# A change to a kernel

A Trainium2 kernel in raw Bass. Each change is traced through the code before it is run; then its result is given, and at the end why.

## The inputs

From the reference program:

~~~python
D_MODEL = 1024
BATCH = 1
SEQ = 1024
DEPTH = 1
D_MIX = D_MODEL
D_POOL = D_MIX // 2
D_CONV = D_MIX - D_POOL
POOL_WINDOWS = (2, 4, 8, 16)
N_POOL_GROUPS = len(POOL_WINDOWS)
POOL_GROUP = D_POOL // N_POOL_GROUPS
CONV_WIDTH = 31
N_CONV_HEADS = 4
CONV_HEAD = D_CONV // N_CONV_HEADS
D_IN = D_POOL + 2 * D_CONV
N_GROUPS = 4
EXPERTS_PER_GROUP = 8
N_EXPERTS = N_GROUPS * EXPERTS_PER_GROUP
TOP_K_FINE = 2
D_EXPERT = D_MODEL // 2
MOE_BLOCK = 128
D_PLE = 256
LN_EPS = 1e-5
DN_ALPHA = (2 * DEPTH) ** 0.25
DN_BETA = (8 * DEPTH) ** -0.25
kernel_name = "hybrid_pool_conv_hmoe_deepnorm"
_drawn_inputs = setup_inputs
def setup_inputs(seed: int = 0) -> dict:
    key = jax.random.key(seed)
    k = jax.random.split(key, 26)
    f32 = jnp.float32
    nrm = lambda kk, shape, s: jax.random.normal(kk, shape, f32) * s
    L = DEPTH
    return {
        "x": nrm(k[0], (BATCH, SEQ, D_MODEL), 1.0),
        "p": nrm(k[1], (DEPTH, BATCH, SEQ, D_PLE), 1.0),
        "w_in": nrm(k[2], (L, D_MODEL, D_IN), D_MODEL ** -0.5),
        "w_pool_mix": nrm(k[3], (L, N_POOL_GROUPS, POOL_GROUP, POOL_GROUP), POOL_GROUP ** -0.5),
        "pool_scale": 1.0 + nrm(k[4], (L, D_POOL), 0.1),
        "w_dw": nrm(k[5], (L, CONV_WIDTH, D_CONV), CONV_WIDTH ** -0.5),
        "b_dw": nrm(k[6], (L, D_CONV), 0.01),
        "conv_ln_g": 1.0 + nrm(k[7], (L, D_CONV), 0.05),
        "conv_ln_b": nrm(k[8], (L, D_CONV), 0.01),
        "w_out": nrm(k[9], (L, D_MIX, D_MODEL), D_MIX ** -0.5 * DN_BETA),
        "ln1_g": 1.0 + nrm(k[10], (L, D_MODEL), 0.05),
        "ln1_b": nrm(k[11], (L, D_MODEL), 0.01),
        "w_coarse": nrm(k[12], (L, D_MODEL, N_GROUPS), D_MODEL ** -0.5),
        "b_coarse": nrm(k[13], (L, N_GROUPS), 0.01),
        "w_fine": nrm(k[14], (L, D_MODEL, N_EXPERTS), D_MODEL ** -0.5),
        "b_fine": nrm(k[15], (L, N_EXPERTS), 0.01),
        "w_gate": nrm(k[16], (L, N_EXPERTS, D_MODEL, D_EXPERT), D_MODEL ** -0.5),
        "w_up": nrm(k[17], (L, N_EXPERTS, D_MODEL, D_EXPERT), D_MODEL ** -0.5),
        "w_down": nrm(k[18], (L, N_EXPERTS, D_EXPERT, D_MODEL), D_EXPERT ** -0.5 * DN_BETA),
        "ln2_g": 1.0 + nrm(k[19], (L, D_MODEL), 0.05),
        "ln2_b": nrm(k[20], (L, D_MODEL), 0.01),
        "w_ple_proj": nrm(k[21], (L, D_PLE, D_MODEL), D_PLE ** -0.5 * DN_BETA),
        "w_ple_gate": nrm(k[22], (L, D_MODEL, D_MODEL), D_MODEL ** -0.5),
        "ln3_g": 1.0 + nrm(k[23], (L, D_MODEL), 0.05),
        "ln3_b": nrm(k[24], (L, D_MODEL), 0.01),
    }
def setup_inputs(seed=0):
    import zlib
    import numpy as np
    out = dict(_drawn_inputs(seed))
    spreads = {}
    factors = {'b_dw': 8.0,
     'conv_ln_g': 3.51,
     'conv_ln_b': 23.682,
     'ln1_b': 4.179,
     'b_coarse': 25.034,
     'b_fine': 25.139,
     'ln2_b': 6.087,
     'ln3_b': 5.698}
    for name, (base, spread) in spreads.items():
        noise = np.random.default_rng([zlib.crc32(name.encode()), seed]).standard_normal(out[name].shape)
        drawn = base * np.exp(spread * noise) if base else spread * noise
        out[name] = __import__('jax').numpy.asarray(drawn.astype(out[name].dtype))
    for name, factor in factors.items():
        out[name] = (out[name] * factor).astype(out[name].dtype)
    return out
~~~

## The kernel

This version passes the check below. Parts that the changes do not touch are left out, as marked.

~~~python
# ... lines 1 to 6 stand in the diff
                ln2_g, ln2_b, w_ple_proj, w_ple_gate, ln3_g, ln3_b, out, *debug):
    f32, f32r, i32 = mybir.dt.float32, mybir.dt.float32r, mybir.dt.int32
    ALU, ACT, AX = mybir.AluOpType, mybir.ActivationFunctionType, mybir.AxisListType
    ADD, SUB, MUL = ALU.add, ALU.subtract, ALU.mult
    _, S, D = x.shape
    TT = S // P
    KC = D // P
    HALF = S // 2
    DEPTH = p.shape[0]
    DP = p.shape[3]
    KP = DP // P
    NPG = w_pool_mix.shape[1]
    DPOOL = NPG * P
    DCONV = w_dw.shape[2]
    HEADS = DCONV // P
    TAPS = w_dw.shape[1]
    WINDOWS = [2 << g for g in range(NPG)]
    NG = w_coarse.shape[2]
    NE = w_fine.shape[2]
    EG = NE // NG
    NR = NG + NE
    FE = w_gate.shape[3]
    KF = FE // P
    KH = KC // 2
# ... lines 31 to 38 stand in the diff
    BIG = 8192.0
    NPRM = TAPS + 4
    PAD = TAPS - 1
    OTHER_TAPS = 7
    DVE_TAPS = TAPS - OTHER_TAPS
# ... lines 44 to 58 stand in the diff
            for n in shape[1:]:
                size *= n
            a = at(name, shape, dt, top[0])
            top[0] += (size + 31) // 32 * 32
# ... lines 63 to 68 stand in the diff
        prm = fix("prm", [P, HEADS, NPRM])
        wr = fix("wr", [P, KC, NR])
# ... lines 71 to 76 stand in the diff
        thr = fix("thr", [P, S // BT])
        rev4 = fix("rev4", [P, NG])
        rev8 = fix("rev8", [P, EG])
        rcnt = fix("rcnt", [P, WPAD])
        epsv = fix("epsv", [P, 1])
        onev = fix("onev", [P, NE])
        lg = fix("lg", [P, TT, NR])
        wts = fix("wts", [P, 2, TT])
        gtab = fix("gtab", [P, MAXB + 1], i32)
        stab = fix("stab", [P, MAXB], i32)
        bnd = fix("bnd", [P, NE + 1], i32)
        gidx = fix("gidx", [P, 1], i32)
        sidx = fix("sidx", [P, 1], i32)
        sidx_last = fix("sidx_last", [P, 1], i32)
        SCR = top[0]
        SCR_END = 229368
# ... lines 93 to 99 stand in the diff
        win3 = at("win3", [P, S], f32, P1 + 12288)
        wcs = [at(f"wcs{j}", [P, KC, P], f32, P2 + j * 4096) for j in range(3)]
        prod = [at(f"prod{b}", [P, S], f32, FIX + b * 4096) for b in range(3)]
        acc2 = at("acc2", [P, S], f32, FIX + 3 * 4096)
        yv = at("yv", [P, S], f32, FIX + 4 * 4096)
        sqr = at("sqr", [P, TT, P], f32, FIX + 5 * 4096)
        diag = at("diag", [P, TT, P], f32, FIX + 6 * 4096)
        wmix = at("wmix", [P, NPG, P], f32, P2 + 12288)
        rows = at("rows", [NPRM, DCONV], f32, P2 + 12288 + 2048)
        scr = [SCR]
        def scratch(name, shape, dt=f32):
# ... lines 111 to 115 left out
            if scr[0] > SCR_END:
                raise ValueError(name)
# ... lines 118 to 126 left out
        woh = at("woh", [P, KC, D], f32r, RING)
        wol = at("wol", [P, KC, D], f32r, RING + SLOT)
        wor = at("wor", [P, KC, D], f32, RING + SLOT)
        hb = [at(f"hb{b}", [P, D], f32, P2 + b * 4096) for b in range(2)]
        g1 = at("g1", [P, D], f32, P2 + 8192)
        b1 = at("b1", [P, D], f32, P2 + 12288)
# ... lines 133 to 136 left out
        vt1 = scratch("vt1", [P, D])
# ... lines 138 to 142 left out
        hblk = scratch("hblk", [P, D // 2])
        hTb = scratch("hTb", [P, KC // 2, 2, BT])
        sg = scratch("sg", [P, FE // 2])
        gact = scratch("gact", [P, FE // 2])
        aT = scratch("aT", [P, KF // 2, 2, BT])
# ... lines 148 to 153 stand in the diff
        base = scratch("base", [P, TT, NE])
        ohhi = scratch("ohhi", [P, 2 * TT, MAXB])
        ohlo = at("ohlo", [P, 2 * TT, P], f32, P2)
        ohab = at("ohab", [P, 2 * TT, 2, MAXB], f32, P2 + 8192)
        small = [RSCR + 2048 + 1024 + 1024 + 4096]
# ... lines 159 to 166 left out
        cd = tiny("cd", [P, TT, NG])
        ce = tiny("ce", [P, TT, NG])
        cs = tiny("cs", [P, TT])
        ohg = tiny("ohg", [P, TT, NG])
# ... lines 171 to 174 left out
        ex = tiny("ex", [P, TT])
        tpre = tiny("tpre", [P, TT + 1, NE])
        nbf = tiny("nbf", [P, NE])
        incl = tiny("incl", [P, NE])
        cmp16 = tiny("cmp16", [P, NE, S // BT])
# ... lines 180 to 200 stand in the diff
        pt = [scratch(f"pt{b}", [P, DP]) for b in range(2)]
        pTh = [scratch(f"pTh{b}", [P, KP, P], f32r) for b in range(2)]
        pTl = [scratch(f"pTl{b}", [P, KP, P], f32r) for b in range(2)]
        turn3 = scratch("turn3", [P, 1])
        st2 = scratch("st2", [P, 2, 6])
# ... lines 206 to 212 left out
        h_dram = nc.dram_tensor("h_dram", [2 * S, D // 2], f32, kind="Internal").ap()
        y_dram = nc.dram_tensor("y_dram", [4 * S, D // 2], f32, kind="Internal").ap()
        def sem(name):
            return ctx.enter_context(nc.semaphore(name))
        x_in = [sem(f"x_in{c}") for c in range(TT // 2)]
        x_again = [sem(f"x_again{c}") for c in range(2)]
# ... lines 219 to 251 left out
        conv_out = sem("conv_out")
# ... lines 253 to 257 left out
        ml_ready = sem("ml_ready")
        op_done = sem("op_done")
        v1_ready = sem("v1_ready")
        var1_ready = sem("var1_ready")
# ... lines 262 to 268 stand in the diff
        lg_ready = sem("lg_ready")
        crs_ready = sem("crs_ready")
        diag_ready = sem("diag_ready")
        inv_done = sem("inv_done")
        ln1_own = sem("ln1_own")
        ln2_own = sem("ln2_own")
# ... lines 275 to 285 left out
        part_in = [[sem(f"part_in{s}_{m}") for m in range(6)] for s in range(SLOTS)]
# ... lines 287 to 305 left out
        yp_in = [sem(f"yp_in{b}") for b in range(2)]
# ... lines 307 to 349 left out
        def _(sp):
            w_in_v = w_in[0].rearrange("(k q) n -> q k n", q=P)
            def chunk(j, i):
                sp.dma_start(wcs[j][:, :, :], w_in_v[:, :, bass.ds(chunk_col(j, i), P)]).then_inc(wc_in[j], 16)
            x_v = x[0].rearrange("(t q) d -> q t d", q=P)
            def load_x(c, done):
                sp.dma_start(xh[:, 2 * c:2 * c + 2, :], x_v[:, 2 * c:2 * c + 2, :]).then_inc(done, 16)
# ... lines 357 to 363 left out
            for i in range(1, HEADS):
# ... lines 365 to 367 left out
            sp.wait_ge(z_done[2], 2 * HEADS)
# ... lines 369 to 374 left out
            sp.wait_ge(conv_ready, HEADS)
            sp.dma_start(xh[:, 0:TT // 2, :], x_v[:, 0:TT // 2, :]).then_inc(x_again[0], 16)
            wg_v = w_gate[0].rearrange("(g e) (k q) f -> e g q k f", g=NG, q=P)
            wu_v = w_up[0].rearrange("(g e) (k q) f -> e g q k f", g=NG, q=P)
# ... lines 379 to 397 stand in the diff
            def store_h(t, b, at_least):
                if at_least == TT - 1:
# ... lines 400 to 406 stand in the diff
                sp.wait_ge(h_ready, t + 1)
                sp.dma_start(h_rows[bass.ds(t, 1), :, :].rearrange("a q n -> (a q) n"), hb[b][:, :]).then_inc(h_stored[b], 16)
# ... lines 409 to 418 stand in the diff
                for m in range(6):
                    if m == 0:
                        sp.wait_ge(gu_done, sp_end)
# ... lines 422 to 440 stand in the diff
                if c:
                    sp.wait_ge(ple_in, 16 * c)
                sp.dma_start(wgr[:, 2 * c:2 * c + 2, :], wpg_v[:, 2 * c:2 * c + 2, :]).then_inc(ple_in, 16)
            sp.dma_start(wpr[:, :, :], w_ple_proj[0].rearrange("(k q) n -> q k n", q=P)).then_inc(ple_in, 16)
            sp_all = sp.value_load(bnd[0:1, NE:NE + 1], min_val=NE, max_val=MAXB - 1)
# ... lines 446 to 451 stand in the diff
            def load_tile(t, b):
                sp.dma_start(yp[b][:, :, :].rearrange("q c n -> q (c n)"),
                             y_rows[bass.ds(t, 1), :, :].rearrange("a q n -> (a q) n")).then_inc(yp_in[b], 16)
                sp.dma_start(pt[b][:, :], p_rows[bass.ds(t, 1), :, :].rearrange("a q n -> (a q) n")).then_inc(pt_in[b], 16)
# ... lines 456 to 461 stand in the diff
                sp.dma_start(dst[:, :], bc_row(v)).then_inc(ln3_in, 16)
            for t in range(2, 4):
                sp.wait_ge(v2_ready, t - 1)
                sp.wait_ge(yt_done, t - 1)
                load_tile(t, t % 2)
            for t in range(TT):
# ... lines 468 to 472 left out
                sp.dma_start(out_rows[t, :, :], ob[t % 2][:, :]).then_inc(o_stored[t % 2], 16)
# ... lines 474 to 476 left out
        def _(pool):
# ... lines 478 to 485 left out
            for r, v in ((slice(0, TAPS), w_dw[0]), (slice(TAPS, TAPS + 1), b_dw), (slice(TAPS + 1, TAPS + 2), conv_ln_g),
                         (slice(TAPS + 2, TAPS + 3), conv_ln_b), (slice(TAPS + 3, TAPS + 4), pool_scale)):
                pool.dma_start(rows[r, :], v).then_inc(rows_in, 16)
            pool.dma_start(wmix[:, :, :], w_pool_mix[0].rearrange("g c d -> c g d")).then_inc(small_in, 16)
            pool.dma_start(wr[:, :, 0:NG], w_coarse[0].rearrange("(k q) n -> q k n", q=P)).then_inc(small_in, 16)
            pool.dma_start(wr[:, :, NG:NR], w_fine[0].rearrange("(k q) n -> q k n", q=P)).then_inc(small_in, 16)
            pool.dma_start(rbias[:, 0:NG], bc_row(b_coarse)).then_inc(small_in, 16)
            pool.dma_start(rbias[:, NG:NR], bc_row(b_fine)).then_inc(small_in, 16)
# ... lines 494 to 520 left out
            def windows(g):
                pool.wait_ge(up_ready, 2 * (g + 1))
                src, pad = upT, WPAD
# ... lines 524 to 529 left out
                while w < WINDOWS[g]:
                    dst = dsts[n % 2]
# ... lines 532 to 544 left out
            def other_taps(i, which):
                for a in which:
# ... lines 547 to 550 left out
                    if a == 1:
                        if i:
                            pool.wait_ge(conv_ready, i)
                        nc.gpsimd.tensor_tensor(acc2[:, :], prod[(n - 1) % 3][:, :], prod[n % 3][:, :], ADD).then_inc(prod_used, 2)
                    else:
                        pool.wait_ge(prod_used, n)
                        nc.gpsimd.tensor_tensor(acc2[:, :], acc2[:, :], prod[n % 3][:, :], ADD).then_inc(prod_used, 1)
# ... lines 558 to 574 left out
            def gather(n):
                nc.gpsimd.tensor_copy(gidx[:, :], gtab[:, bass.ds(n, 1)]).then_inc(gidx_ready, 1)
# ... lines 577 to 582 left out
            def scatter(n, first=False, last=False):
                idx, src = (sidx_last, yb_last) if last else (sidx, yb)
                if not (first or last):
                    pool.wait_ge(scat, n * 16)
                nc.gpsimd.tensor_copy(idx[:, :], stab[:, bass.ds(n, 1)]).then_inc(sidx_ready, 1)
# ... lines 588 to 613 left out
            def scale_shift(t, b, _):
                pool.wait_ge(n3_ready, t + 1)
                nc.gpsimd.tensor_tensor(ob[b][:, :], ob[b][:, :], g3[:, :], MUL).then_inc(m3_ready, 1)
                pool.wait_ge(m3_ready, t + 1)
                nc.gpsimd.tensor_tensor(ob[b][:, :], ob[b][:, :], b3[:, :], ADD).then_inc(o_ready, 1)
            pairs(pool, scale_shift)
        @block.scalar
        def _(act):
            CP = ACT.Copy
            def high(j, i):
                act.wait_ge(wc_in[j], 16 * (i + 1))
                nc.scalar.activation(wch[j][:, :, :], wcs[j][:, :, :], CP).then_inc(wch_ready[j], 1)
            for t in range(TT):
                act.wait_ge(xt_done, t + 1)
                nc.scalar.activation(xTh[:, :, t * P:(t + 1) * P],
                                     bank(4 + 2 * (t % 2), 2).rearrange("q (k m) -> q k m", k=KC), CP).then_inc(xh_ready, 1)
# ... lines 630 to 640 left out
            def pool_input(i, th):
# ... lines 642 to 644 left out
                nc.scalar.activation(upT[:, WPAD + th * HALF:WPAD + (th + 1) * HALF], bank(4 + th), CP).then_inc(up_ready, 1)
            def pool_output(i, banks=6):
                for th in range(2):
                    act.wait_ge(mix_done, 2 * i + th + 1)
                    nc.scalar.activation(mixT[:, i, th * HALF:(th + 1) * HALF],
                                         bank(banks + th), CP, scale=prm[:, i, NPRM - 1:NPRM]).then_inc(mix_ready, 1)
# ... lines 651 to 656 left out
            def head_swish(i):
                act.wait_ge(yn_ready, i + 1)
                nc.scalar.activation(mixT[:, i + NPG, :], yv[:, :], ACT.Silu,
                                     scale=cur[i % 2][:, TAPS + 1:TAPS + 2], bias=cur[i % 2][:, TAPS + 2:TAPS + 3]).then_inc(conv_out, 1)
            def products(i, which):
                act.wait_ge(u_ready, 2 * (i + 1))
                for a in which:
# ... lines 664 to 667 left out
                    nc.scalar.activation(prod[n % 3][:, :], uT[:, j:j + S], CP, scale=prm[:, i, j:j + 1]).then_inc(prod_ready, 1)
# ... lines 669 to 677 left out
            for i in range(1, HEADS):
# ... lines 679 to 691 left out
                if i < HEADS - 1:
                    high(2, i + 1)
                head_swish(i - 1)
            def w_out_high(k):
                act.wait_ge(wo_in[k // 2], 16)
                nc.scalar.activation(woh[:, k, :], wor[:, k, :], CP).then_inc(woh_ready, 1)
            for k in range(KC):
                w_out_high(k)
            head_square(HEADS - 1)
            head_deviation(HEADS - 1)
            pool_output(HEADS - 1, banks=4)
            head_swish(HEADS - 1)
            def split_mix(t, b):
                nc.scalar.activation(mh[b][:, :, :], mixT[:, :, tile_cols(t)], CP).then_inc(mh_ready, 1)
            def evac_ht(t, b):
                act.wait_ge(ht_done, t + 1)
                nc.scalar.activation(hTt[:, :, :], bank(4, 2).rearrange("q (k m) -> q k m", k=KC), CP).then_inc(ht_ready, 1)
            act.wait_ge(conv_out, HEADS)
            act.wait_ge(mix_ready, 2 * NPG)
            split_mix(0, 0)
            def proj_tile(t, b, at_least):
                if at_least < TT - 1:
                    if at_least >= 1:
                        act.wait_ge(op_done, t)
                    split_mix(t + 1, 1 - b)
                if at_least >= 1:
# ... lines 718 to 725 stand in the diff
            nc.scalar.activation(ce[:, :, :], cd[:, :, :], ACT.Exp).then_inc(ce_ready, 1)
            act.wait_ge(m2_ready, 1)
            nc.scalar.activation(ex[:, :], m2[:, :], ACT.Exp).then_inc(ex_ready, 1)
            act.wait_ge(tab_ready, 1)
            act_blocks = act.value_load(bnd[0:1, NE:NE + 1], min_val=NE, max_val=MAXB - 1)
            def act_silu(n):
                act.wait_ge(gu_done, n + 1)
                nc.scalar.activation(sg[:, :], bank(0)[:, 0:FE // 2], ACT.Silu).then_inc(silu_ready, 1)
            def act_at(n):
                act.wait_ge(at_done, n + 1)
                nc.scalar.activation(aT[:, :, :, :].rearrange("q c h m -> q (c h m)"), bank(2)[:, 0:FE // 2], CP).then_inc(at_ready, 1)
            def act_y(n, first=False):
# ... lines 738 to 740 left out
                nc.scalar.activation(yb[:, :], bank(3), CP).then_inc(y_ready, 1)
# ... lines 742 to 751 left out
            nc.scalar.activation(yb_last[:, :], bank(3), CP).then_inc(y_ready, 1)
            act.wait_ge(ple_in, 16 * (KC // 2 + 1))
            act.wait_ge(down_done, act_blocks)
            for k in range(KP):
                nc.scalar.activation(wph[:, k, :], wpr[:, k, :], CP).then_inc(wgh_ready, 1)
            for k in range(KC):
                nc.scalar.activation(wgh[:, k, :], wgr[:, k, :], CP).then_inc(wgh_ready, 1)
            def finish_tile(t, first=False):
                for c in range(2):
                    act.wait_ge(gate_done, 2 * t + c + 1)
                    if not first:
                        act.wait_ge(z3_ready, t)
                    nc.scalar.activation(sg3[:, c * 512:(c + 1) * 512], bank(3 + c), ACT.Sigmoid).then_inc(sig3_ready, 1)
                act.wait_ge(var3_ready, t + 1)
                nc.scalar.activation(sd3[:, 0:1], mv3[:, 1:2], ACT.Sqrt, bias=epsv[:, :]).then_inc(sd3_ready, 1)
# ... lines 767 to 772 stand in the diff
                act.wait_ge(yt_done, t + 1)
# ... lines 774 to 782 stand in the diff
        @block.vector
        def _(dve):
            V = nc.vector
            n_own = [0]
# ... lines 787 to 793 left out
            for t in range(TT):
                dve.wait_ge(xh_ready, t + 1)
                cols = slice(t * P, (t + 1) * P)
# ... lines 797 to 803 left out
            V.tensor_copy(prm[:, :, :].rearrange("q h n -> q (h n)"), bank(7)[:, 0:HEADS * NPRM]).then_inc(prm_ready, 1)
# ... lines 805 to 811 left out
            def inverse(i):
# ... lines 813 to 815 left out
                V.tensor_tensor(diag[:, :, :], ident[:, :].unsqueeze(1).broadcast_to([P, TT, P]),
                                crs[:, :].unsqueeze(2).broadcast_to([P, TT, P]), MUL).then_inc(diag_ready, 1)
            def normalise(i):
                dve.wait_ge(inv_done, 2 * (i + 1))
                V.tensor_tensor(yv[:, :], yv[:, :], bank(6, 2), MUL).then_inc(yn_ready, 1)
            def conv_head(i):
                b = i % 2
                c = cur[b]
                if i >= 2:
                    dve.wait_ge(conv_out, i - 1)
# ... lines 826 to 828 left out
                for th in range(2):
# ... lines 830 to 832 left out
                    V.tensor_tensor(uT[:, PAD + th * HALF:PAD + (th + 1) * HALF], bank(th), sig1[:, cols], MUL).then_inc(u_ready, 1)
# ... lines 834 to 837 left out
                V.tensor_scalar(acc0[:, :], uT[:, 0:S], c[:, 0:1], c[:, TAPS:TAPS + 1], MUL, ADD).then_inc(conv_step, 1)
                V.tensor_scalar(acc1[:, :], uT[:, 1:1 + S], c[:, 1:2], None, MUL).then_inc(conv_step, 1)
                for j in range(2, DVE_TAPS):
# ... lines 841 to 848 left out
                    V.scalar_tensor_tensor(acc[:, :], uT[:, j:j + S], c[:, j:j + 1], acc[:, :], MUL, ADD).then_inc(conv_step, 1)
# ... lines 850 to 852 left out
                V.tensor_tensor(acc[:, :], acc[:, :], acc2[:, :], ADD).then_inc(conv_step, 1)
                dve.wait_ge(conv_step, (i + 1) * NSTEP)
                if i:
                    dve.wait_ge(conv_out, i)
                V.tensor_tensor(yv[:, :], acc0[:, :], acc1[:, :], ADD).then_inc(conv_ready, 1)
# ... lines 858 to 876 left out
            def logits(t, b):
                dve.wait_ge(rt_done, t + 1)
                V.tensor_tensor(lg[:, bass.ds(t, 1), :].rearrange("q a n -> q (a n)"), bank(6 + b)[:, 0:NR], rbias[:, :], ADD).then_inc(lg_ready, 1)
# ... lines 880 to 882 left out
            for c in range(2):
                dve.wait_ge(x_again[c], 16)
            LN1 = 5
            def proj_tile(t, b, at_least):
                xt = xh[:, bass.ds(t, 1), :].rearrange("q a n -> q (a n)")
                if at_least >= 1:
                    dve.wait_ge(h_ready, t)
                if at_least < TT - 1:
                    if at_least >= 1:
# ... lines 892 to 894 left out
                V.scalar_tensor_tensor(vt1[:, :], xt, ALPHA, bank(2 * b, 2), MUL, ADD).then_inc(v1_ready, 1)
                dve.wait_ge(v1_ready, t + 1)
# ... lines 897 to 905 left out
                dve.wait_ge(var1_ready, t + 1)
                V.tensor_scalar(vt1[:, :], vt1[:, :], mv1[:, 0:1], sd1[:, 1:2], SUB, MUL).then_inc(ln1_own, 1)
                dve.wait_ge(ln1_own, n + 4)
                V.tensor_tensor(vt1[:, :], vt1[:, :], g1[:, :], MUL).then_inc(ln1_own, 1)
# ... lines 910 to 916 stand in the diff
                    logits(t - 2, b)
            pairs(dve, proj_tile)
            logits(TT - 2, 0)
            logits(TT - 1, 1)
            dve.wait_ge(lg_ready, TT)
            coarse = lg[:, :, 0:NG]
            fine = lg[:, :, NG:NR].rearrange("q t (g e) -> q t g e", g=NG)
# ... lines 924 to 926 left out
            V.tensor_tensor(cd[:, :, :], coarse, over(cm[:, :].unsqueeze(2), TT, NG), SUB).then_inc(cd_ready, 1)
            dve.wait_ge(cd_ready, 1)
            own(V.tensor_scalar(ohg[:, :, :], cd[:, :, :], 0.0, None, ALU.is_ge))
            own(V.tensor_tensor(ohg[:, :, :], ohg[:, :, :], over(rev4[:, :].unsqueeze(1), TT, NG), MUL))
            own(V.tensor_reduce(cm[:, :], ohg[:, :, :], op=ALU.max, axis=AX.X))
            own(V.tensor_tensor(ohg[:, :, :], over(rev4[:, :].unsqueeze(1), TT, NG), over(cm[:, :].unsqueeze(2), TT, NG), ALU.is_equal))
            own(V.tensor_tensor(gsel[:, :, :, :], fine, over(ohg[:, :, :].unsqueeze(3), TT, NG, EG), MUL))
            own(V.tensor_reduce(sel[:, :, :], gsel[:, :, :, :].rearrange("q t g e -> q t e g"), op=ADD, axis=AX.X))
            own(V.tensor_reduce(cm[:, :], sel[:, :, :], op=ALU.max, axis=AX.X))
            own(V.tensor_tensor(sel[:, :, :], sel[:, :, :], over(cm[:, :].unsqueeze(2), TT, EG), SUB))
            def first_max(src, limit, dst):
                own(V.tensor_tensor(dst, src, limit, ALU.is_ge))
                own(V.tensor_tensor(dst, dst, over(rev8[:, :].unsqueeze(1), TT, EG), MUL))
                own(V.tensor_reduce(cm[:, :], dst, op=ALU.max, axis=AX.X))
                own(V.tensor_tensor(dst, over(rev8[:, :].unsqueeze(1), TT, EG), over(cm[:, :].unsqueeze(2), TT, EG), ALU.is_equal))
            own(V.memset(m2[:, :], 0.0))
            first_max(sel[:, :, :], over(m2[:, :].unsqueeze(2), TT, EG), oh12[:, 0, :, :])
            own(V.scalar_tensor_tensor(sel2[:, :, :], oh12[:, 0, :, :], -1e30, sel[:, :, :], MUL, ADD))
            V.tensor_reduce(m2[:, :], sel2[:, :, :], op=ALU.max, axis=AX.X).then_inc(m2_ready, 1)
            dve.wait_ge(m2_ready, 1)
            first_max(sel2[:, :, :], over(m2[:, :].unsqueeze(2), TT, EG), oh12[:, 1, :, :])
            for k in range(2):
                own(V.tensor_tensor(onehot[:, k, :, :, :], over(ohg[:, :, :].unsqueeze(2), TT, EG, NG),
                                    over(oh12[:, k, :, :].unsqueeze(3), TT, EG, NG), MUL))
            V.tensor_tensor(both[:, :, :], onehot[:, 0, :, :, :].rearrange("q t e g -> q t (e g)"),
                            onehot[:, 1, :, :, :].rearrange("q t e g -> q t (e g)"), ADD).then_inc(oneh_ready, 1)
            dve.wait_ge(ce_ready, 1)
            own(V.tensor_reduce(cs[:, :], ce[:, :, :], op=ADD, axis=AX.X))
            dve.wait_ge(ex_ready, 1)
            own(V.scalar_tensor_tensor(cs[:, :], ex[:, :], 1.0, cs[:, :], ADD, MUL))
            own(V.reciprocal(wts[:, 0, :], cs[:, :]))
            own(V.tensor_tensor(wts[:, 1, :], wts[:, 0, :], ex[:, :], MUL))
            dve.wait_ge(rank_done, 1)
            tot = bank(1)[:, 0:TT * NE].rearrange("q (t e) -> q t e", t=TT)
            rank = bank(0)[:, 0:TT * NE].rearrange("q (t e) -> q t e", t=TT)
            own(V.memset(tpre[:, 0, :], 0.0))
            for t in range(TT):
                own(V.tensor_tensor(tpre[:, t + 1, :], tpre[:, t, :], tot[:, t, :], ADD))
            own(V.tensor_tensor(cmp16[:, :, :], over(tpre[:, TT, :].unsqueeze(2), NE, S // BT),
                                over(thr[:, :].unsqueeze(1), NE, S // BT), ALU.is_gt))
            own(V.tensor_reduce(nbf[:, :], cmp16[:, :, :], op=ADD, axis=AX.X))
            own(V.tensor_tensor_scan(incl[:, :], onev[:, :], nbf[:, :], 0.0, MUL, ADD))
            own(V.memset(bnd[:, 0:1], 0))
            own(V.tensor_copy(bnd[:, 1:NE + 1], incl[:, :]))
            own(V.tensor_tensor(nbf[:, :], incl[:, :], nbf[:, :], SUB))
            own(V.scalar_tensor_tensor(base[:, :, :], over(nbf[:, :].unsqueeze(1), TT, NE), float(BT), tpre[:, 0:TT, :], MUL, ADD))
            own(V.tensor_tensor(base[:, :, :], base[:, :, :], rank, ADD))
            for k in range(2):
                own(V.tensor_tensor(onehot[:, k, :, :, :].rearrange("q t e g -> q t (e g)"),
                                    onehot[:, k, :, :, :].rearrange("q t e g -> q t (e g)"), base[:, :, :], MUL))
                own(V.tensor_reduce(posf[:, k * TT:(k + 1) * TT], onehot[:, k, :, :, :].rearrange("q t e g -> q t (e g)"),
                                    op=ADD, axis=AX.X))
            own(V.tensor_copy(posi[:, :], posf[:, :]))
            own(V.tensor_scalar(posi[:, :], posi[:, :], 6, None, ALU.arith_shift_right))
            own(V.tensor_copy(hif[:, :], posi[:, :]))
# ... lines 982 to 988 stand in the diff
                own(V.tensor_tensor(ohhi[:, c, :], over(io64[:, :].unsqueeze(1), TT, MAXB), over(hif[:, c].unsqueeze(2), TT, MAXB), ALU.is_equal))
                V.tensor_tensor(ohab[:, c, 0, :], ohhi[:, c, :], over(tokA[:, k, :].unsqueeze(2), TT, MAXB), MUL)
                V.tensor_tensor(ohab[:, c, 1, :], ohhi[:, c, :], over(tokB[:, k, :].unsqueeze(2), TT, MAXB), MUL).then_inc(oh_ready, 1)
            dve.wait_ge(tab_done, 1)
            own(V.memset(gtab[:, MAXB:MAXB + 1], int(BIG)))
            own(V.tensor_scalar(gtab[:, 0:MAXB], bank(0)[:, 0:MAXB], halfv[:, :], None, ADD))
            V.tensor_scalar(stab[:, :], bank(0)[:, MAXB:2 * MAXB], halfv[:, :], None, ADD).then_inc(tab_ready, 1)
            dve.wait_ge(tab_ready, 1)
            dve_blocks = dve.value_load(bnd[0:1, NE:NE + 1], min_val=NE, max_val=MAXB - 1)
# ... lines 998 to 1001 left out
            with dve.Fori(0, dve_blocks) as n:
                dve.wait_ge(silu_ready, n + 1)
                V.tensor_tensor(gact[:, :], sg[:, :], bank(0)[:, FE // 2:FE], MUL).then_inc(gact_ready, 1)
                h_block(n + 2)
            for k in range(0, KP + KC, 2):
# ... lines 1007 to 1010 left out
            def finish_tile(t, b, at_least):
# ... lines 1012 to 1014 left out
                if at_least >= 1:
                    dve.wait_ge(n3_ready, t)
                V.tensor_tensor(z3[:, :], sg3[:, :], bank(5, 2), MUL).then_inc(ln3_own, 1)
                dve.wait_ge(ln3_own, n + 1)
                dve.wait_ge(y_kept, t + 1)
                V.tensor_tensor(z3[:, :], xh[:, bass.ds(t, 1), :].rearrange("q a n -> q (a n)"), z3[:, :], ADD).then_inc(z3_ready, 1)
                dve.wait_ge(z3_ready, t + 1)
                for c in range(2):
                    V.bn_stats(st3[:, c, :], z3[:, c * 512:(c + 1) * 512]).then_inc(ln3_own, 1)
# ... lines 1024 to 1030 left out
                if at_least >= 2:
                    dve.wait_ge(o_stored[b], (t - b) * 8)
                V.tensor_scalar(ob[b][:, :], z3[:, :], mv3[:, 0:1], sd3[:, 0:1], SUB, MUL).then_inc(n3_ready, 1)
            def norm_tile(t, b, at_least):
                n = t * 5
                xt = xh[:, bass.ds(t, 1), :].rearrange("q a n -> q (a n)")
                dve.wait_ge(yp_in[b], (t - b) * 8 + 16)
# ... lines 1038 to 1044 stand in the diff
                for c in range(2):
                    V.bn_stats(st2[:, c, :], yt[b][:, c * 512:(c + 1) * 512]).then_inc(ln2_own, 1)
                dve.wait_ge(ln2_own, n + 3)
                V.memset(turn3[:, :], 0.0)
                V.bn_aggr(mv2[:, :], st2[:, :, :].rearrange("q c s -> q (c s)")).then_inc(var2_ready, 1)
                dve.wait_ge(sd2_ready, t + 1)
                dve.wait_ge(var2_ready, t + 1)
                V.reciprocal(sd3[:, 1:2], sd3[:, 1:2]).then_inc(ln2_own, 1)
                dve.wait_ge(ln2_own, n + 4)
                V.tensor_scalar(yt[b][:, :], yt[b][:, :], mv2[:, 0:1], sd3[:, 1:2], SUB, MUL).then_inc(ln2_own, 1)
                dve.wait_ge(ln2_own, n + 5)
                V.tensor_tensor(yt[b][:, :], yt[b][:, :], g2[:, :], MUL).then_inc(y2_own, 1)
                dve.wait_ge(y2_own, t + 1)
                V.tensor_tensor(yt[b][:, :], yt[b][:, :], b2[:, :], ADD).then_inc(y2_ready, 1)
            norm_tile(0, 0, 0)
            def last_tile(t, b, at_least):
                dve.wait_ge(yth_ready, t + 1)
                V.tensor_tensor(pTl[b][:, :, :], bank(2)[:, 0:DP].rearrange("q (k m) -> q k m", k=KP),
                                pTh[b][:, :, :].bitcast(f32), SUB)
                V.tensor_tensor(yTl[b][:, :, :], bank(0, 2).rearrange("q (k m) -> q k m", k=KC),
                                yTh[b][:, :, :].bitcast(f32), SUB).then_inc(ytl_ready, 1)
                if at_least < TT - 1:
                    norm_tile(t + 1, 1 - b, at_least + 1)
                if at_least >= 1:
                    finish_tile(t - 1, 1 - b, at_least - 1)
# ... lines 1070 to 1072 left out
        def _(pe):
# ... lines 1074 to 1154 left out
            def route(t, b):
                pe.wait_ge(h_ready, t + 1)
# ... lines 1157 to 1164 left out
            def proj_tile(t, b, at_least):
                pe.wait_ge(ml_ready, t + 1)
                if at_least >= 2:
                    pe.wait_ge(v1_ready, t - 1)
# ... lines 1169 to 1187 left out
            T.matmul(bank(0)[:, 0:TT * NE], before[:, :], M, start=True, stop=True)
            T.matmul(bank(1)[:, 0:TT * NE], ones[:, :], M, start=True, stop=True).then_inc(rank_done, 1)
            for a in range(2 * TT):
                if a % TT == 0:
                    pe.wait_ge(oh_ready, a // TT + 1)
                ins = T.matmul(bank(0)[:, 0:2 * MAXB], ohlo[:, a, :], ohab[:, a, :, :].rearrange("q c n -> q (c n)"),
# ... lines 1194 to 1201 left out
            def gate_up(n, s, r):
                pe.wait_ge(hbt_ready, n + 1)
                for k in range(KC):
                    if k % KH == 0:
                        for m in range(2):
                            pe.wait_ge(part_in[s][m + 2 * (k // KH)], 16 * (r + 1))
                    for j in range(2):
                        ins = T.matmul(ps[j * BT:(j + 1) * BT, 0, :].rearrange("q (c n) -> q c n", c=2),
                                       hTb[:, k % KH, k // KH, :], gu_w[s][:, k, :, j * (FE // 2):(j + 1) * (FE // 2)],
# ... lines 1211 to 1213 left out
            def turn_product(n):
                pe.wait_ge(gact_ready, n + 1)
                for c in range(KF // 2):
                    ins = T.transpose(bank(2)[:, c * P:(c + 1) * P], gact[:, c * P:(c + 1) * P], ident[:, :])
                ins.then_inc(at_done, 1)
            def down(n, s, r):
# ... lines 1220 to 1229 stand in the diff
            def expert(v, s, r, s_before=None, r_before=None):
                lo = pe.value_load(bnd[0:1, bass.ds(v, 1)], min_val=0, max_val=MAXB)
                hi = pe.value_load(bnd[0:1, bass.ds(v + 1, 1)], min_val=1, max_val=MAXB)
                gate_up(lo, s, r)
                if s_before is not None:
                    down(lo, s_before, r_before)
                turn_product(lo)
                more = lo + 1
                with pe.If(hi > more):
                    with pe.Fori(more, hi) as n:
                        gate_up(n, s, r)
                        down(n, s, r)
# ... lines 1242 to 1244 left out
            with pe.Fori(0, (NE - 1) // SLOTS) as r:
                for s in range(1, SLOTS):
                    expert(SLOTS * r + s, s, r, s - 1, r)
                expert(SLOTS * r + SLOTS, 0, r + 1, SLOTS - 1, r)
            for v in range((NE - 1) // SLOTS * SLOTS + 1, NE):
                pe_blocks = expert(v, v % SLOTS, v // SLOTS, (v - 1) % SLOTS, (v - 1) // SLOTS)
            down(pe_blocks, (NE - 1) % SLOTS, (NE - 1) // SLOTS)
            pe.wait_ge(wgl_ready, (KC + KP) // 2)
            pe.wait_ge(wgl_pool_ready, (KC + KP) // 2)
            def turn(t, b, at_least):
                pe.wait_ge(pt_in[b], (t - b) * 8 + 16)
                pe.wait_ge(y2_ready, t + 1)
                if at_least >= 1:
                    pe.wait_ge(ytl_ready, t)
                for k in range(KP):
                    T.transpose(bank(2)[:, k * P:(k + 1) * P], pt[b][:, k * P:(k + 1) * P], ident[:, :])
                for k in range(KC):
                    ins = T.transpose(ps[:, k // 4, (k % 4) * P:(k % 4 + 1) * P], yt[b][:, k * P:(k + 1) * P], ident[:, :])
# ... lines 1263 to 1288 left out
def kernel(**inputs):
# ... lines 1290 to 1295 left out
    for name in _INS:
        a = _np.ascontiguousarray(inputs[name])
        arrays[f"in_{name}_dram"] = a
        args.append(nc.dram_tensor(f"in_{name}_dram", a.shape, _mybir.dt.from_np(a.dtype), kind="ExternalInput").ap())
    shape = inputs['x'].shape
    args.append(nc.dram_tensor("out_0_dram", shape, _mybir.dt.float32, kind="ExternalOutput").ap())
# ... lines 1302 to 1304 left out
~~~

## The check

Each version is built for the chip and then run in the instruction-level simulator with its race detector on. The run must end, and the outputs must be finite and agree with the reference within bounds. A version can fail by a data race, a semaphore race, a deadlock, NaN or inf, wrong values, a read of memory that it has not written, or a refusal by the build. The simulator fills memory that was never written with NaN and refuses most reads of bytes that still belong to an earlier tile.

## Change 1, to the kernel above

~~~diff
--- before.py
+++ after.py
@@ -1,6 +1,7 @@
 import concourse.bass as bass
 from concourse import mybir
 from contextlib import ExitStack
+from math import lcm
 P = 128
 def build_block(nc, x, p, w_in, w_pool_mix, pool_scale, w_dw, b_dw, conv_ln_g, conv_ln_b, w_out,
                 ln1_g, ln1_b, w_coarse, b_coarse, w_fine, b_fine, w_gate, w_up, w_down,
@@ -31,8 +32,9 @@
     BT = 64
     MAXB = 64
     IN_FLIGHT = 3
-    SLOTS = 3
-    ROUND = NG * SLOTS
+    RING_SLOTS = 3
+    SLOTS = RING_SLOTS + 1
+    ROUND = lcm(NG, SLOTS)
     NG_TURN = ROUND // NG
     ALPHA = float((2 * DEPTH) ** 0.25)
     EPS = 1e-5
@@ -44,15 +46,22 @@
     WPAD = 16
     ctx = ExitStack()
     with ctx:
+        def wd_row(s, k):
+            if s < RING_SLOTS:
+                return wd_w[s][:, k, :]
+            return wd_a[:, k, :] if k < KF - 1 else wd_b[:, :]
+        def got(s, m, n):
+            return (32 if (s, m) == (RING_SLOTS, 5) else 16) * n
         RING = 16512
         GU = KC * 2 * FE * 4
         WD = KF * D * 4
         SLOT = GU + WD
-        FIX = RING + SLOTS * SLOT
+        FIX = RING + RING_SLOTS * SLOT
         def at(name, shape, dt, offset):
             return nc.alloc_sbuf_tensor_at(name, shape, dt, offset=offset)
-        gu_w = [at(f"gu_w{s}", [P, KC, 2, FE], f32, RING + s * SLOT) for s in range(SLOTS)]
-        wd_w = [at(f"wd_w{s}", [P, KF, D], f32, RING + s * SLOT + GU) for s in range(SLOTS)]
+        gu_w = [at(f"gu_w{s}", [P, KC, 2, FE], f32, RING + s * SLOT) for s in range(RING_SLOTS)]
+        wd_w = [at(f"wd_w{s}", [P, KF, D], f32, RING + s * SLOT + GU) for s in range(RING_SLOTS)]
+        gu_w.append(at(f"gu_w{RING_SLOTS}", [P, KC, 2, FE], f32, FIX))
         top = [FIX]
         def fix(name, shape, dt=f32):
             size = 4
@@ -63,6 +72,7 @@
             return a
         xh = fix("xh", [P, TT, D])
         ident = fix("ident", [P, P])
+        CONSTS = top[0]
         meanw = fix("meanw", [P, P])
         ones = fix("ones", [P, P])
         before = fix("before", [P, P])
@@ -71,6 +81,8 @@
         rbias = fix("rbias", [P, NR])
         io64 = fix("io64", [P, MAXB])
         iolo = fix("iolo", [P, P])
+        if top[0] - CONSTS < D * 4:
+            raise ValueError("no room for a row of down")
         tokA = fix("tokA", [P, 2, TT])
         tokB = fix("tokB", [P, 2, TT])
         halfv = fix("halfv", [P, 1])
@@ -93,7 +105,7 @@
         xTh = at("xTh", [P, KC, S], f32r, RING)
         xTl = at("xTl", [P, KC, S], f32r, RING + SLOT)
         mixT = at("mixT", [P, KC, S], f32, RING + 2 * SLOT)
-        P0, P1, P2 = (RING + s * SLOT + GU for s in range(SLOTS))
+        P0, P1, P2 = (RING + s * SLOT + GU for s in range(RING_SLOTS))
         wch = [at(f"wch{j}", [P, KC, P], f32r, P0 + j * 4096) for j in range(3)]
         wcl = [at(f"wcl{j}", [P, KC, P], f32r, (P0 + 3 * 4096, P1, P1 + 4096)[j]) for j in range(3)]
         win2 = at("win2", [P, S], f32, P1 + 8192)
@@ -148,6 +160,10 @@
         yb = scratch("yb", [P, D // 2])
         yb_last = scratch("yb_last", [P, D // 2])
         RSCR = scr[0]
+        if RSCR + (KF - 1) * D * 4 > SCR_END:
+            raise ValueError("no room for down")
+        wd_a = at("wd_a", [P, KF - 1, D], f32, RSCR)
+        wd_b = at("wd_b", [P, D], f32, CONSTS)
         onehot = scratch("onehot", [P, 2, TT, EG, NG])
         gsel = scratch("gsel", [P, TT, NG, EG])
         both = at("both", [P, TT, NE], f32, scr[0] - TT * NE * 4)
@@ -180,21 +196,21 @@
         posf = tiny("posf", [P, 2 * TT])
         posi = tiny("posi", [P, 2 * TT], i32)
         hif = tiny("hif", [P, 2 * TT])
-        wgr = at("wgr", [P, KC, D], f32, RING + 2 * SLOT)
-        wpr = at("wpr", [P, KP, D], f32, RING + 2 * SLOT + GU)
-        wgl = at("wgl", [P, KC, D], f32r, RING + 2 * SLOT)
-        wpl = at("wpl", [P, KP, D], f32r, RING + 2 * SLOT + GU)
-        wph = at("wph", [P, KP, D], f32r, RING + 2 * SLOT + GU + KP * D * 4)
-        wgh = at("wgh", [P, KC, D], f32r, RING)
-        yp = [at(f"yp{b}", [P, 2, D], f32, RING + GU + b * 8192) for b in range(2)]
-        yt = [at(f"yt{b}", [P, D], f32, RING + SLOT + b * 4096) for b in range(2)]
-        yTh = [at(f"yTh{b}", [P, KC, P], f32r, RING + SLOT + 8192 + b * 4096) for b in range(2)]
-        yTl = [at(f"yTl{b}", [P, KC, P], f32r, RING + SLOT + 16384 + b * 4096) for b in range(2)]
-        sg3 = at("sg3", [P, D], f32, RING + SLOT + 24576)
-        z3 = at("z3", [P, D], f32, RING + SLOT + 28672)
-        ob = [at(f"ob{b}", [P, D], f32, RING + SLOT + 32768 + b * 4096) for b in range(2)]
-        g2 = at("g2", [P, D], f32, RING + SLOT + 40960)
-        b2 = at("b2", [P, D], f32, RING + SLOT + 45056)
+        wgr = at("wgr", [P, KC, D], f32, RING)
+        wpr = at("wpr", [P, KP, D], f32, RING + GU)
+        wgl = at("wgl", [P, KC, D], f32r, RING)
+        wpl = at("wpl", [P, KP, D], f32r, RING + GU)
+        wph = at("wph", [P, KP, D], f32r, RING + GU + KP * D * 4)
+        wgh = at("wgh", [P, KC, D], f32r, RING + SLOT)
+        yp = [at(f"yp{b}", [P, 2, D], f32, RING + SLOT + GU + b * 8192) for b in range(2)]
+        yt = [at(f"yt{b}", [P, D], f32, RING + 2 * SLOT + b * 4096) for b in range(2)]
+        yTh = [at(f"yTh{b}", [P, KC, P], f32r, RING + 2 * SLOT + 8192 + b * 4096) for b in range(2)]
+        yTl = [at(f"yTl{b}", [P, KC, P], f32r, RING + 2 * SLOT + 16384 + b * 4096) for b in range(2)]
+        sg3 = at("sg3", [P, D], f32, RING + 2 * SLOT + 24576)
+        z3 = at("z3", [P, D], f32, RING + 2 * SLOT + 28672)
+        ob = [at(f"ob{b}", [P, D], f32, RING + 2 * SLOT + 32768 + b * 4096) for b in range(2)]
+        g2 = at("g2", [P, D], f32, RING + 2 * SLOT + 40960)
+        b2 = at("b2", [P, D], f32, RING + 2 * SLOT + 45056)
         scr[0] = SCR
         g3 = scratch("g3", [P, D])
         b3 = scratch("b3", [P, D])
@@ -262,7 +278,8 @@
         sd1_ready = sem("sd1_ready")
         h_ready = sem("h_ready")
         h_stored = [sem(f"h_stored{b}") for b in range(2)]
-        h_kept = sem("h_kept")
+        h_again = [sem(f"h_again{c}") for c in range(2)]
+        w1_ready = sem("w1_ready")
         ht_done = sem("ht_done")
         ht_ready = sem("ht_ready")
         rt_done = sem("rt_done")
@@ -379,19 +396,20 @@
             wd_v = w_down[0].rearrange("(g e) (k q) d -> e g q k d", g=NG, q=P)
             def piece(v, s, m, turn=0):
                 e, g = NG_TURN * turn + v // NG, v % NG
+                def load(dst, src, ks):
+                    sp.dma_start(dst, src[bass.ds(e, 1), g, :, ks, :].rearrange("a q k n -> (a q) k n")).then_inc(part_in[s][m], 16)
                 if m < 4:
-                    src = (wg_v, wu_v)[m % 2]
                     ks = slice(m // 2 * KH, (m // 2 + 1) * KH)
-                    dst = gu_w[s][:, ks, m % 2, :]
+                    load(gu_w[s][:, ks, m % 2, :], (wg_v, wu_v)[m % 2], ks)
+                elif s < RING_SLOTS:
+                    ks = slice((m - 4) * KF // 2, (m - 3) * KF // 2)
+                    load(wd_w[s][:, ks, :], wd_v, ks)
+                elif m == 4:
+                    load(wd_a[:, 0:KF // 2, :], wd_v, slice(0, KF // 2))
                 else:
-                    src = wd_v
-                    ks = slice((m - 4) * KF // 2, (m - 3) * KF // 2)
-                    dst = wd_w[s][:, ks, :]
-                sp.dma_start(dst, src[bass.ds(e, 1), g, :, ks, :].rearrange("a q k n -> (a q) k n"))\
-                  .then_inc(part_in[s][m], 16)
-            sp.wait_ge(conv_out, HEADS)
-            sp.dma_start(xh[:, TT // 2:TT, :], x_v[:, TT // 2:TT, :]).then_inc(x_again[1], 16)
-            for v in range(SLOTS - 1):
+                    load(wd_a[:, KF // 2:KF - 1, :], wd_v, slice(KF // 2, KF - 1))
+                    load(wd_b[:, :].unsqueeze(1), wd_v, slice(KF - 1, KF))
+            for v in range(RING_SLOTS - 1):
                 for m in (4, 5):
                     piece(v, v, m)
             h_rows = h_dram.rearrange("(t q c) n -> t q (c n)", q=P, c=2)
@@ -400,7 +418,7 @@
                     sp.wait_ge(mh_ready, TT)
                     sp.wait_ge(ml_ready, TT)
                     for m in range(4):
-                        piece(SLOTS - 1, SLOTS - 1, m)
+                        piece(RING_SLOTS - 1, RING_SLOTS - 1, m)
                     sp.wait_ge(op_done, TT)
                     for m in range(4):
                         piece(0, 0, m)
@@ -409,10 +427,16 @@
             pairs(sp, store_h)
             for m in range(4):
                 piece(1, 1, m)
+            sp.wait_ge(v1_ready, TT)
+            for m in range(4):
+                piece(RING_SLOTS, RING_SLOTS, m)
             sp.wait_ge(tab_ready, 1)
             sp.wait_ge(hbt_done, 1)
-            for m in (4, 5):
-                piece(SLOTS - 1, SLOTS - 1, m)
+            for s in (RING_SLOTS - 1, RING_SLOTS):
+                for m in (4, 5):
+                    if s == RING_SLOTS:
+                        sp.wait_ge(part_in[s - 1][m], 16)
+                    piece(s, s, m)
             def next_expert(v, turn):
                 s, r = v % SLOTS, ROUND // SLOTS * turn + v // SLOTS
                 sp_end = sp.value_load(bnd[0:1, bass.ds(ROUND * turn + v - (SLOTS - 1), 1)], min_val=1, max_val=MAXB)
@@ -422,19 +446,19 @@
                     if m == 4:
                         sp.wait_ge(down_done, sp_end)
                     if m >= IN_FLIGHT:
-                        sp.wait_ge(part_in[s][m - IN_FLIGHT], 16 * (r + 1))
+                        sp.wait_ge(part_in[s][m - IN_FLIGHT], got(s, m - IN_FLIGHT, r + 1))
                     elif s:
-                        sp.wait_ge(part_in[s - 1][m + 6 - IN_FLIGHT], 16 * (r + 1))
+                        sp.wait_ge(part_in[s - 1][m + 6 - IN_FLIGHT], got(s - 1, m + 6 - IN_FLIGHT, r + 1))
                     else:
-                        sp.wait_ge(part_in[SLOTS - 1][m + 6 - IN_FLIGHT], 16 * r)
+                        sp.wait_ge(part_in[SLOTS - 1][m + 6 - IN_FLIGHT], got(SLOTS - 1, m + 6 - IN_FLIGHT, r))
                     piece(v, s, m, turn)
             with sp.Fori(0, (NE - SLOTS) // ROUND) as turn:
                 for v in range(SLOTS, SLOTS + ROUND):
                     next_expert(v, turn)
             for v in range(SLOTS + (NE - SLOTS) // ROUND * ROUND, NE):
                 next_expert(v, 0)
-            last2 = (NE - 1) // SLOTS * SLOTS - 1
-            sp_end = sp.value_load(bnd[0:1, last2 + 1:last2 + 2], min_val=1, max_val=MAXB - 1)
+            last0 = (NE - 1) // SLOTS * SLOTS
+            sp_end = sp.value_load(bnd[0:1, last0 + 1:last0 + 2], min_val=1, max_val=MAXB - 1)
             sp.wait_ge(down_done, sp_end)
             wpg_v = w_ple_gate[0].rearrange("(k q) n -> q k n", q=P)
             for c in range(KC // 2):
@@ -446,6 +470,8 @@
             sp.wait_ge(down_done, sp_all)
             for v, dst in ((ln2_g, g2), (ln2_b, b2)):
                 sp.dma_start(dst[:, :], bc_row(v)).then_inc(ln2_in, 16)
+            h_tiles = h_dram.rearrange("(t q c) n -> q t (c n)", q=P, c=2)
+            sp.dma_start(xh[:, 0:2, :], h_tiles[:, 0:2, :]).then_inc(h_again[0], 16)
             y_rows = y_dram.rearrange("(t q c) n -> t q (c n)", q=P, c=4)
             p_rows = p[0].rearrange("a (t q) n -> (a t) q n", q=P)
             out_rows = out.rearrange("a (t q) n -> (a t) q n", q=P)
@@ -456,6 +482,7 @@
             sp.wait_ge(scat, sp_all * 16)
             load_tile(0, 0)
             load_tile(1, 1)
+            sp.dma_start(xh[:, 2:TT, :], h_tiles[:, 2:TT, :]).then_inc(h_again[1], 16)
             sp.wait_ge(gath, sp_all * 16 + 32)
             sp.wait_ge(wgl_ready, 1)
             for v, dst in ((ln3_g, g3), (ln3_b, b3)):
@@ -718,8 +745,6 @@
                     evac_ht(t - 1, 1 - b)
                 act.wait_ge(var1_ready, t + 1)
                 nc.scalar.activation(sd1[:, 0:1], mv1[:, 1:2], ACT.Sqrt, bias=epsv[:, :]).then_inc(sd1_ready, 1)
-                act.wait_ge(h_ready, t + 1)
-                nc.scalar.activation(xh[:, bass.ds(t, 1), :].rearrange("q a n -> q (a n)"), hb[b][:, :], CP, scale=ALPHA).then_inc(h_kept, 1)
             pairs(act, proj_tile)
             evac_ht(TT - 1, 1)
             act.wait_ge(cd_ready, 1)
@@ -767,6 +792,9 @@
             def deviation2(t):
                 act.wait_ge(var2_ready, t + 1)
                 nc.scalar.activation(sd3[:, 1:2], mv2[:, 1:2], ACT.Sqrt, bias=epsv[:, :]).then_inc(sd2_ready, 1)
+            def first_output(t, b):
+                act.wait_ge(yp_in[b], (t - b) * 8 + 16)
+                nc.scalar.activation(yp[b][:, 0, :], yp[b][:, 0, :], CP, scale=wts[:, 0, bass.ds(t, 1)]).then_inc(w1_ready, 1)
             def last_tile(t, b, at_least):
                 act.wait_ge(y2_ready, t + 1)
                 nc.scalar.activation(xh[:, bass.ds(t, 1), :].rearrange("q a n -> q (a n)"), yt[b][:, :], CP, scale=ALPHA).then_inc(y_kept, 1)
@@ -774,9 +802,11 @@
                 nc.scalar.activation(pTh[b][:, :, :], bank(2)[:, 0:DP].rearrange("q (k m) -> q k m", k=KP), CP)
                 nc.scalar.activation(yTh[b][:, :, :], bank(0, 2).rearrange("q (k m) -> q k m", k=KC), CP).then_inc(yth_ready, 1)
                 if at_least < TT - 1:
+                    first_output(t + 1, 1 - b)
                     deviation2(t + 1)
                 if at_least >= 1:
                     finish_tile(t - 1, first=(at_least == 1))
+            first_output(0, 0)
             deviation2(0)
             pairs(act, last_tile)
             finish_tile(TT - 1)
@@ -910,7 +940,6 @@
                 dve.wait_ge(ln1_own, n + 5)
                 if at_least >= 2:
                     dve.wait_ge(h_stored[b], (t - b) * 8)
-                    dve.wait_ge(h_kept, t - 1)
                     dve.wait_ge(ht_done, t - 1)
                 V.tensor_tensor(hb[b][:, :], vt1[:, :], b1[:, :], ADD).then_inc(h_ready, 1)
                 if at_least >= 2:
@@ -982,7 +1011,6 @@
             own(V.scalar_tensor_tensor(posf[:, :], hif[:, :], -float(BT), posf[:, :], MUL, ADD))
             for b in range(2):
                 dve.wait_ge(h_stored[b], 16 * TT // 2)
-            dve.wait_ge(h_kept, TT)
             for k in range(2):
                 c = slice(k * TT, (k + 1) * TT)
                 V.tensor_tensor(ohlo[:, c, :], over(iolo[:, :].unsqueeze(1), TT, P), over(posf[:, c].unsqueeze(2), TT, P), ALU.is_equal)
@@ -1038,7 +1066,9 @@
                 if at_least >= 2:
                     dve.wait_ge(y_kept, t - 1)
                     dve.wait_ge(yt_done, t - 1)
-                V.scalar_tensor_tensor(xt, yp[b][:, 0, :], wts[:, 0, bass.ds(t, 1)], xt, MUL, ADD).then_inc(ln2_own, 1)
+                dve.wait_ge(w1_ready, t + 1)
+                dve.wait_ge(h_again[0] if at_least < 2 else h_again[1], 16)
+                V.scalar_tensor_tensor(xt, xt, ALPHA, yp[b][:, 0, :], MUL, ADD).then_inc(ln2_own, 1)
                 dve.wait_ge(ln2_own, n + 1)
                 V.scalar_tensor_tensor(yt[b][:, :], yp[b][:, 1, :], wts[:, 1, bass.ds(t, 1)], xt, MUL, ADD).then_inc(v2_ready, 1)
                 dve.wait_ge(v2_ready, t + 1)
@@ -1220,10 +1250,10 @@
                 pe.wait_ge(at_ready, n)
                 for k in range(KF):
                     if k % (KF // 2) == 0:
-                        pe.wait_ge(part_in[s][4 + k // (KF // 2)], 16 * (r + 1))
+                        pe.wait_ge(part_in[s][4 + k // (KF // 2)], got(s, 4 + k // (KF // 2), r + 1))
                     for j in range(2):
                         ins = T.matmul(ps[j * BT:(j + 1) * BT, 3, :], aT[:, k % (KF // 2), k // (KF // 2), :],
-                                       wd_w[s][:, k, j * (D // 2):(j + 1) * (D // 2)],
+                                       wd_row(s, k)[:, j * (D // 2):(j + 1) * (D // 2)],
                                        start=(k == 0), stop=(k == KF - 1))
                 ins.then_inc(down_done, 1)
             h_block(1)
~~~

### Trace

1. The hunks in order.
 - Import and constants: `RING_SLOTS = 3`, `SLOTS = 4`, `ROUND = lcm(NG, SLOTS)`.
 - Helpers `wd_row` and `got`, and a fourth gate/up slot `gu_w3` at FIX.
 - `CONSTS` marker and size guard; P0..P2 from `RING_SLOTS`; `wd_a` at RSCR and `wd_b` at CONSTS.
 - Final-phase buffers move: `wgr`/`wpr` to slot 0, `wgh`/`yp` to slot 1, `yt`..`b2` to slot 2.
 - Semaphore `h_kept` goes; `h_again[0..1]` and `w1_ready` arrive.
 - SP: `piece` is rewritten; after it a wait on `conv_out` and one DMA into `xh` are removed.
 - SP: preload of slot 3, prefetch waits through `got`, `last0`, and reloads of `xh` from `h_dram`.
 - Activation: the ALPHA copy into `xh` is removed and `first_output` is added.
 - Vector: `h_kept` waits are removed; `norm_tile` uses `w1_ready` and `h_again`.
 - PE: `down` uses `got` and `wd_row`.

2. Geometry of the fourth slot. GU = 8*2*512*4 = 32768, WD = 4*1024*4 = 16384, SLOT = 49152. FIX = 16512 + 147456 = 163968. `xh` is 8*1024*4 = 32768 bytes, so `gu_w3` covers exactly `xh` and stops before `ident`. CONSTS = 163968 + 32768 + 512 = 197248. The buffers after it sum to three times 512, 576 for `prm`, 1152 for `wr`, 160 for `rbias`, 256 for `io64` and 512 for `iolo`, which is 4192 against the guard's 4096. No overlap with `tokA`. The `wd_a` extent has its own guard against SCR_END.

3. Round arithmetic. ROUND = 4 and NG_TURN = 1. The SP loop has (32-4)//4 = 7 trips. Trip 0, v = 4: e = 1, g = 0, s = 0, r = 1, and `bnd[1]` ends expert 0, the slot's former owner. Trip 3, v = 6: expert 18, e = 3 + 1 = 4, g = 2, s = 2, r = 4, `bnd[15]` ends expert 14. Trip 6, v = 7: expert 31, s = 3, r = 7, `bnd[28]` ends expert 27. The tail range is range(32, 32), empty. PE takes experts 1 to 28 in seven trips and then 29 to 31, with slots 1, 2, 3 and r = 7. These agree.

4. Semaphore of part 5 in slot 3. Two DMAs each add 16, so one load is worth 32, and `got(3, 5, n)` gives 32n. At m = 2, s = 0, r = 1 the wait is `got(3, 5, 1)` = 32, the full count of both DMAs. PE waits for `got(s, 5, r + 1)`, again the full value. Reload of that part needs `down_done` for the prior expert, so the earlier increments have been waited for. Closed.

5. Does anything still use the bytes `gu_w3` takes? The preload comes after `sp.wait_ge(v1_ready, TT)`, and `v1_ready` is on the `scalar_tensor_tensor` that reads `xh` as `xt`. The Activation copy back into `xh` is gone. That wait covers the last tile's read, provided `xh` holds x in the first place, which step 6 examines.

6. Who fills `xh` a second time? The printed kernel has `sp.wait_ge(conv_ready, HEADS)` followed by `sp.dma_start(xh[:, 0:TT // 2, :], ...)` with `then_inc(x_again[0], 16)`. The second half came from `sp.dma_start(xh[:, TT // 2:TT, :], x_v[:, TT // 2:TT, :]).then_inc(x_again[1], 16)`, placed after `sp.wait_ge(conv_out, HEADS)`. Both lines carry a minus in the diff. Do they return lower down? The added SP lines contain `load`, the `v1_ready` wait, the slot 3 pieces, and two `h_again` DMAs. None names `x_again`. A hidden second incrementer is not offered by any printed line, and the diff adds none.

7. Who waits on it? The vector block still has `for c in range(2): dve.wait_ge(x_again[c], 16)` just before `proj_tile`. `x_again[0]` reaches 16. `x_again[1]` keeps 0, so the second wait cannot be met. Vector stops before tile 0 of the projection, and `v1_ready` and `h_ready` stay at 0.

8. Consequences by queue. SP, in `store_h(0, ...)`, waits for `h_ready` >= 1. Activation in `proj_tile(0)` waits for `var1_ready` >= 1, whose producer is behind the blocked Vector wait. PE in `route` waits for `h_ready`. SP has no instruction between the `x_again[0]` load and that wait which could raise `x_again[1]`. All four stand still on every schedule; the debugging page of the Trainium skill names an unsatisfiable semaphore wait as a usual cause of a hang.

9. Does the lost `conv_out` wait open a race as well? The pieces m = 4 and 5 for v = 0 and 1 now follow `conv_ready` >= 4 without the `conv_out` wait. For v = 1, m = 5 they write P1 + 8192 to P1 + 16384, which is `win2` and `win3`. The last head's `conv_out` came after `pool_output(HEADS - 1, banks=4)` on Activation, which waits for `mix_done`. That wait between the window reads and the DMA is gone. Whether the last mix matmul reads those bytes, and whether PE finishes it before `conv_ready` reaches 4, lies in left-out lines. The race is possible, not established.

10. Remaining places, briefly. `last0` = 28 gives `bnd[29]`, the end of expert 28 and so of slot 0, matching `wgr` in slot 0. `h_again[0]` reloads tiles 0 and 1 after `down_done` reaches `sp_all`, so `gu_w3` has been read. `first_output` waits for `yp_in`, and Vector waits for `w1_ready` t + 1 before reading the scaled half. `h_dram` times ALPHA replaces the former kept copy, the same value. `wd_b` overwrites router constants after `tab_ready`, when the tables are finished. `wd_b[:, :].unsqueeze(1)` has three dims, as does its source.

11. Weighing. The fourth slot, its counts and the reload from `h_dram` hold in the printed lines. The possible race on `win2`/`win3` depends on unseen order. The missing increment of `x_again[1]` is met on every schedule and stops Vector before its first projection tile. The forecast is a hang, with a data race as the second candidate.

Verdict before the run: it deadlocks (chance of passing: 3 in 100).

### Result

The version deadlocked.

~~~text
DeadlockException: Deadlock detected!
simulate(): machine quiescent with 45 timeline(s) still parked — deadlock:
  core 0 I-1118: parked on SemWait { wait: SyncWait { sync_type: semaphore, id: 159, ant_name: Some("var1_ready"), wait_mode: sem_ge_imm, wait_value: Some(1), wait_reg: None }, receive_overhead_ns: 8 }
  core 0 I-1723: parked on SemWait { wait: SyncWait { sync_type: semaphore, id: 105, ant_name: Some("x_again1"), wait_mode: sem_ge_imm, wait_value: Some(16), wait_reg: None }, receive_overhead_ns: 11 }
  core 0 I-242: parked on SemWait { wait: SyncWait { sync_type: semaphore, id: 161, ant_name: Some("h_ready"), wait_mode: sem_ge_imm, wait_value: Some(1), wait_reg: None }, receive_overhead_ns: 0 }
  core 0 I-3296: parked on SemWait { wait: SyncWait { sync_type: semaphore, id: 156, ant_name: Some("ml_ready"), wait_mode: sem_ge_imm, wait_value: Some(2), wait_reg: None }, receive_overhead_ns: 29 }
[cut]
~~~

## Trying a fix

Steps 6 and 7 found this fault. The message's `x_again1`, parked with wait value 16, is `x_again[1]`, whose only printed increment the change removed. The repair must restore that load of `xh` and its `conv_out` wait, before the `RING_SLOTS - 1` preloads.

~~~diff
--- before.py
+++ after.py
@@ -410,4 +410,6 @@
                     load(wd_a[:, KF // 2:KF - 1, :], wd_v, slice(KF // 2, KF - 1))
                     load(wd_b[:, :].unsqueeze(1), wd_v, slice(KF - 1, KF))
+            sp.wait_ge(conv_out, HEADS)
+            sp.dma_start(xh[:, TT // 2:TT, :], x_v[:, TT // 2:TT, :]).then_inc(x_again[1], 16)
             for v in range(RING_SLOTS - 1):
                 for m in (4, 5):
~~~

`x_again[1]` again reaches 16, and tiles 4 to 7 of `xh` hold x before Vector reads them. The wait for four `conv_out` increments again stands before the loads over `win2` and `win3`. No bytes or counts are added, and `gu_w3` still follows `v1_ready` at 8. The remaining risk is a fault hidden by the early stop, in the fourth slot's reuse of router memory or the reload of `xh`; the printed waits appear to cover both. Chance of passing: 87 in 100.

The patched version passed the check.

The pass confirms that the restored load and wait end the hang, and that the check finds no further fault in the fourth slot or the reload of `xh`; the patched version was not run on a chip. The patch cures the fault, since `xh` gets its second half of x and no part of the change is given up. No run tested the `conv_out` wait alone. The printed lines show why it is needed: tiles 4 to 6 of `xh` lie on the bytes of `yv`, `sqr` and `diag`, and `conv_out` is raised by the `head_swish` that reads `yv`.

## Why change 1 failed

The rule is in the code: a `wait_ge` passes only once increments have brought its semaphore to the value it names. Before the change, the DMA below `piece` supplied the 16 for `x_again[1]`, and the `conv_out` wait ahead of that DMA also held back the preloads of down. A chip would hang too: the hang-debugging page of the Trainium skill lists an unsatisfiable semaphore wait as a cause. No chip run is shown.

The trace in hindsight. The forecast was right and by the true cause; steps 6 and 7 decided it. Step 8 is false in "PE in `route` waits for `h_ready`": the message shows `ml_ready` >= 2, which is PE's wait in `proj_tile` at t = 1. The hang stands regardless. The result settles that no left-out line brings `x_again[1]` to 16. Step 9's possible race on `win2` and `win3` rested on left-out lines, and the patched version has the `conv_out` wait ahead of those preloads again. The recounted sums in steps 2 to 4 (4192 bytes, 7 trips, `bnd[28]`, 32) hold.

To carry over. When a rewrite of a helper also deletes statements next to it, list every semaphore they increment and find each remaining wait on it, along with the accesses that a deleted wait used to order.
